# A change to a kernel

A Trainium2 kernel in Tile for eight cores. Each change is traced through the code before it is run; then its result is given, and at the end why.

## The inputs

From the reference program:

~~~python
D_MODEL = 1024
BATCH = 1
SEQ = 256
DEPTH = 1
N_META = 16
LEAD = 128
N_PAD = LEAD - N_META
M_HEADS = 4
M_HEAD_DIM = D_MODEL // M_HEADS
M_INNER = M_HEADS * M_HEAD_DIM
CONV_W = 4
CHUNK = 64
F_BIAS_LO = 3.0
F_BIAS_HI = 6.0
A_HEADS = 8
A_HEAD_DIM = D_MODEL // (2 * A_HEADS)
A_VDIM = 2 * A_HEAD_DIM
A_INNER = A_HEADS * A_VDIM
Q_BLOCK = 128
N_EXPERTS = 16
N_GROUPS = 4
EXPERTS_PER_GROUP = N_EXPERTS // N_GROUPS
TOP_K = 2
D_EXPERT = D_MODEL
DN_ALPHA = (2 * DEPTH) ** 0.25
DN_BETA = (8 * DEPTH) ** -0.25
LN_EPS = 1e-5
NEG = -1e30
SPLITS = (M_INNER, M_INNER, M_HEADS, M_HEADS, A_INNER, A_INNER, A_INNER, D_MODEL, D_MODEL)
D_IN = 7176
kernel_name = 'hybrid_mlstm_diffattn_groupmoe_block'
~~~

The reference program's inputs, by name, type and shape, before any split over the cores:

~~~text
x: bfloat16 [1, 256, 1024]
meta_tokens: bfloat16 [16, 1024]
ln_in_g: bfloat16 [1024]
ln_in_b: bfloat16 [1024]
w_in: bfloat16 [1, 1024, 7176]
conv_w: bfloat16 [1, 4, 1024]
conv_b: bfloat16 [1, 1024]
wq_m: bfloat16 [1, 4, 256, 256]
wk_m: bfloat16 [1, 4, 256, 256]
wv_m: bfloat16 [1, 4, 256, 256]
b_i: bfloat16 [1, 4]
b_f: bfloat16 [1, 4]
m_norm_g: bfloat16 [1, 1024]
lam_q1: bfloat16 [1, 64]
lam_k1: bfloat16 [1, 64]
lam_q2: bfloat16 [1, 64]
lam_k2: bfloat16 [1, 64]
a_norm_g: bfloat16 [1, 128]
w_branch_m: bfloat16 [1, 1024, 1024]
w_branch_a: bfloat16 [1, 1024, 1024]
w_out: bfloat16 [1, 1024, 1024]
ln1_g: bfloat16 [1, 1024]
ln1_b: bfloat16 [1, 1024]
ln2_g: bfloat16 [1, 1024]
ln2_b: bfloat16 [1, 1024]
w_router: bfloat16 [1024, 16]
router_bias: bfloat16 [16]
w_gate_e: bfloat16 [1, 16, 1024, 1024]
w_up_e: bfloat16 [1, 16, 1024, 1024]
w_down_e: bfloat16 [1, 16, 1024, 1024]
~~~

## The kernel

This version passes the check below.

~~~python
import concourse.bass as bass
from concourse import mybir
BF, H, F = mybir.dt.bfloat16, mybir.dt.float16, mybir.dt.float32
AF = mybir.ActivationFunctionType
OP = mybir.AluOpType
AX = mybir.AxisListType
CORES = ("core_a", "core_b", "hbm")
HEADS = ("core_a", "core_b")
G8 = [list(range(8))]
ALPHA = 2.0 ** 0.25
EPS = 1e-5
CAP = 64
LAM0 = 0.8 - 0.6
NEG = -1e30
DEPTH = 4
HOLD = {16: "ya", 17: "ym", 22: "part", 28: "h1", 30: "wt"}
def input_shard_spec():
    return {
        "conv_w": (None, None, HEADS),
        "conv_b": (None, HEADS),
        "wq_m": (None, HEADS, None, None),
        "wk_m": (None, HEADS, None, None),
        "wv_m": (None, HEADS, None, None),
        "b_i": (None, HEADS),
        "b_f": (None, HEADS),
        "m_norm_g": (None, HEADS),
        "w_branch_m": (None, None, CORES),
        "w_branch_a": (None, None, CORES),
        "w_out": (None, CORES, None),
        "w_gate_e": (None, CORES, None, None),
        "w_up_e": (None, CORES, None, None),
        "w_down_e": (None, CORES, None, None),
    }
def kernel(tc, ins, outs):
    nc = tc.nc
    pid = nc.partition_id()
    V, S, T, P, Y = nc.vector, nc.scalar, nc.tensor, nc.gpsimd, nc.sync
    TOK = ((0, 0, 16), (1, 16, 128), (2, 144, 128))
    with tc.sbuf_pool(name="sb", bufs=1) as sb, tc.psum_pool(name="ps", bufs=8) as ps, tc.manual_schedule():
        def bank(name, dt=F):
            return ps.tile([128, 512] if dt == F else [128, 1024], dt, name=name, tag="bank")
        def tl(name, shape, dt=F, tag=None):
            return sb.tile([128, *shape], dt, name=name, tag=tag or name)
        def warm(n, width=128):
            wb = bank("wb")
            for _ in range(n):
                T.matmul(wb[:, :width], lhsT=ones16[:, :128], rhs=ones16[:, :width], start=True, stop=True)
        sync = mybir.DependencyInfo(mybir.DependencyClass.Sync, mybir.DependencyReason.DATA)
        def after(inst, dep):
            tc.add_manual_dep(inst.ins, dep.ins.name, sync, reason="load order")
        win = ins["w_in"][0]
        def wload(name, n, start):
            t = tl(name, [8, n], BF, tag=name)
            Y.dma_start(out=t[:], in_=win[:, bass.ds(start, n)].rearrange("(k p) n -> p k n", p=128))
            return t
        ones16 = tl("ones16", [272], H)
        V.memset(ones16[:], 1.0)
        prow = sb.tile([16, 128], BF, name="prow")
        prow2 = sb.tile([16, 128], BF, name="prow2")
        V.memset(prow2[:], 0.0)
        xt = tl("xt", [2, 1024], BF, tag="xt")
        x3 = ins["x"][0].rearrange("(t p) d -> p t d", p=128)
        for c in range(2):
            Y.dma_start(out=xt[:, 0, c * 512 : c * 512 + 512], in_=x3[:, 0, c * 512 : c * 512 + 512])
        Y.dma_start(out=xt[:, 1], in_=x3[:, 1])
        S.preload_act_table_set("natural_log_exp_and_others")
        xme = tl("xme", [128], BF)
        S.dma_start(out=xme[:], in_=ins["meta_tokens"].rearrange("i (k d) -> (i k) d", k=8))
        S.dma_start(out=prow[0:8], in_=ins["ln_in_g"][:].rearrange("(k p) -> k p", p=128))
        S.dma_start(out=prow[8:16], in_=ins["ln_in_b"][:].rearrange("(k p) -> k p", p=128))
        I32 = mybir.dt.int32
        iof, io8, io32 = tl("iof", [128], H), tl("io8", [128], H), tl("io32", [128], H)
        pin, pii, pcl = tl("pin", [1], I32), tl("pii", [2], I32), tl("pcl", [3])
        kw = dict(allow_small_or_imprecise_dtypes=True)
        P.iota(pin[:], [[0, 1]], base=0, channel_multiplier=1)
        P.iota(iof[:], [[1, 128]], base=0, channel_multiplier=0, **kw)
        P.iota(io8[:], [[1, 16], [0, 8]], base=0, channel_multiplier=0, **kw)
        P.iota(io32[:], [[0, 4], [1, 32]], base=0, channel_multiplier=0, **kw)
        io4 = sb.tile([4, 128], H, name="io4")
        P.iota(io4[:], [[1, 4], [0, 32]], base=0, channel_multiplier=0, **kw)
        V.tensor_scalar(pii[:, 0:1], pin[:], 3, None, OP.logical_shift_right)
        V.tensor_scalar(pii[:, 1:2], pin[:], 31, None, OP.bitwise_and)
        V.tensor_copy(out=pcl[:, 0:1], in_=pin[:])
        V.tensor_copy(out=pcl[:, 1:3], in_=pii[:])
        id16t, tri = tl("id16", [128], H), tl("tri", [272], H)
        id16 = id16t[:]
        V.tensor_scalar(id16, iof[:], pcl[:, 0:1], None, OP.is_equal)
        a48s = tl("a48s", [256])
        V.tensor_scalar(a48s[:, 128:256], io8[:], pcl[:, 1:2], 0.125, OP.is_equal, OP.mult)
        idb = tl("idb", [128], BF)
        V.tensor_copy(out=idb[:], in_=id16)
        m3 = tl("m3", [384], BF)
        maskt = tl("maskt", [128], BF)
        maskd = maskt[:]
        iota1 = tl("iota1", [CAP], H)
        sel4 = sb.tile([4, 128], BF, name="sel4")
        bif = sb.tile([1, 2], BF, name="bif")
        P.dma_start(out=bif[:, 0:1], in_=ins["b_i"][:, :])
        P.dma_start(out=bif[:, 1:2], in_=ins["b_f"][:, :])
        P.dma_start(out=prow2[0:8], in_=ins["conv_w"][0].rearrange("t (j p) -> (t j) p", p=128))
        P.dma_start(out=prow2[10:11], in_=ins["a_norm_g"][:, :])
        head, half = pid // 2, pid % 2
        wxm = wload("wxm", 256, head * 256)
        w8 = tl("w8", [8, 8], BF)
        Y.dma_start(out=w8[:], in_=win[:, 2048:2056].rearrange("(k p) n -> p k n", p=128))
        wva = tl("wva", [8, 130], BF)
        Y.dma_start(
            out=wva[:, :, 0:128],
            in_=win[:, bass.ds(pid * 128 + 4104, 128)].rearrange("(k p) n -> p k n", p=128),
        )
        wka = wload("wka", 128, pid * 128 + 3080)
        wqa = wload("wqa", 128, pid * 128 + 2056)
        def hload(name):
            t = tl(name, [2, 256], BF)
            Y.dma_start(out=t[:], in_=ins[name][0, 0].rearrange("(i p) e -> p i e", p=128))
            return t
        wk, wq, wv = hload("wk_m"), hload("wq_m"), hload("wv_m")
        wo = wload("wo", 256, head * 256 + 1024)
        wga = wload("wga", 128, pid * 128 + 5128)
        wgb = wload("wgb", 128, pid * 128 + 6152)
        wba = tl("wba", [8, 128], BF)
        Y.dma_start(out=wba[:], in_=ins["w_branch_a"][0].rearrange("(p k) n -> p k n", p=128))
        wbm = tl("wbm", [8, 128], BF)
        Y.dma_start(out=wbm[:].rearrange("p (m j) n -> p m (j n)", j=2), in_=ins["w_branch_m"][0].rearrange("(m p j) n -> p m (j n)", p=128, j=2))
        wout = tl("wout", [1024], BF)
        chunks = [Y.dma_start(out=wout[:], in_=ins["w_out"][0])]
        we = {nm: [tl(f"{nm}{e}", [8, 1024], BF) for e in range(2)] for nm in ("w_gate_e", "w_up_e", "w_down_e")}
        held = {}
        def chunk(out, in_):
            d = Y.dma_start(out=out, in_=in_)
            n = len(chunks)
            if n in HOLD:
                held[HOLD[n]] = d
            if len(chunks) >= DEPTH:
                after(d, chunks[-DEPTH])
            chunks.append(d)
        for e in range(2):
            for nm in ("w_gate_e", "w_up_e"):
                for k in range(8):
                    chunk(we[nm][e][:, k], ins[nm][0, e, k * 128 : k * 128 + 128])
        for c0, n in ((0, 512), (512, 256), (768, 256)):
            ks = 1024 // n
            for k in range(0, 8, ks):
                for e in range(2):
                    chunk(
                        we["w_down_e"][e][:, k : k + ks, c0 : c0 + n],
                        ins["w_down_e"][0, e, k * 128 : (k + ks) * 128, c0 : c0 + n].rearrange(
                            "(k p) n -> p k n", p=128
                        ),
                    )
        epst = tl("epst", [1])
        V.memset(epst[:], EPS)
        epsr = sb.tile([1, 131], F, name="epsr")
        V.memset(epsr[:, 0:128], 1.0)
        V.memset(epsr[:, 128:129], 0.0)
        V.memset(epsr[:, 129:130], EPS)
        V.memset(epsr[:, 130:131], 0.0)
        mh = tl("mh", [4])
        V.memset(mh[:], -0.5)
        zer = tl("zer", [272])
        zt = tl("zt", [3, 2])
        V.memset(zt[:], 0.0)
        nb2 = tl("nb2", [3, 2])
        V.memset(nb2[:], 0.0)
        xm = tl("xm", [2, 275], H)
        V.memset(xm[:, :, 0:3], 0.0)
        vm = tl("vm", [3, 257], H)
        V.memset(vm[:, :, 256:257], 1.0)
        sel = tl("sel", [1024], BF)
        def prsqrt(out, var, n, scale=1.0):
            ve = tl(out.tensor.name + "_ve", [4])
            V.tensor_scalar(ve[:, :n], var, scale, EPS, OP.mult, OP.add)
            P.tensor_tensor(out, ve[:, :n], mh[:, :n], OP.pow)
        def arsqrt(out, var):
            S.activation(out, var, AF.Ln, bias=epst[:])
            S.activation(out, out, AF.Exp, scale=-0.5)
        cbrow = sb.tile([1, 256], BF, name="cbrow")
        ea = tl("ea", [8, 256], H, tag="ea")
        em = tl("em", [8, 256], H, tag="em")
        comb = tl("comb", [2, 16])
        xn = tl("xn", [2, 1024], H, tag="xn")
        xnm = tl("xnm", [128], H)
        st = tl("st", [2, 6])
        mv = tl("mv", [2])
        rs0 = tl("rs0", [1])
        warm(38)
        for c in range(2):
            V.bn_stats(st[:, c], xt[:, 0, c * 512 : c * 512 + 512])
        V.bn_aggr(mv[:], st[:].rearrange("p c s -> p (c s)"))
        prsqrt(rs0[:], mv[:, 1:2], 1)
        P.dma_start(out=cbrow[:], in_=ins["conv_b"][:, :])
        mgb, mgc = tl("mgb", [2], BF), tl("mgc", [2])
        P.dma_start(out=mgb[:], in_=ins["m_norm_g"][0].rearrange("(p j) -> p j", j=2))
        lamt = sb.tile([1, 4, 64], BF, name="lamt")
        for n, nm in enumerate(["lam_q1", "lam_k1", "lam_q2", "lam_k2"]):
            P.dma_start(out=lamt[:, n], in_=ins[nm][:, :])
        sx = tl("sx", [2])
        V.tensor_scalar(em[:, 0:4].rearrange("p a b -> p (a b)"), xt[:, 1], 1.0, 0.0, OP.mult, OP.add, accum_out=sx[:, 0:1])
        S.activation(xn[:, 1], xt[:, 1], AF.Square, accum_out=sx[:, 1:2])
        ms6, ms2 = tl("ms6", [6]), tl("ms2", [2])
        V.bn_stats(ms6[:], xme[:])
        pps = bank("pps", H)
        ppsb = pps[:].bitcast(BF)
        T.transpose(ppsb[:, :16], prow[:], idb[:16, :16])
        pcol = tl("pcol", [32])
        V.tensor_scalar(xn[:, 0], xt[:, 0], mv[:, 0:1], rs0[:], OP.subtract, OP.mult)
        m1x, nv1, rs1, mrs = tl("m1x", [2]), tl("nv1", [1]), tl("rs1", [1]), tl("mrs", [1])
        V.tensor_scalar(m1x[:], sx[:], 1.0 / 1024, None, OP.mult)
        V.scalar_tensor_tensor(nv1[:], m1x[:, 0:1], m1x[:, 0:1], m1x[:, 1:2], OP.mult, OP.subtract)
        V.tensor_copy(out=pcol[:, 0:16], in_=ppsb[:, :16])
        V.bn_aggr(ms2[:], ms6[:])
        V.scalar_tensor_tensor(ms2[:, 1:2], ms2[:, 0:1], ms2[:, 0:1], ms2[:, 1:2], OP.mult, OP.add)
        tps = [[bank(f"tp{k}", H) for k in range(4)], [bank(f"tq{k}", H) for k in range(2)]]
        hT = tl("hT", [8, 272], H)
        def hslot(k, t):
            n = 4 if t else 2
            return tps[t][k // n][:, (k % n) * 128 : (k % n) * 128 + 128]
        def evac(eng, k, t):
            dst = hT[:, k, 16 + t * 128 : 144 + t * 128]
            if eng is S:
                S.activation(dst, hslot(k, t), AF.Identity, bias=pcol[:, 8 + k : 9 + k], scale=pcol[:, k : k + 1])
            else:
                V.tensor_scalar(dst, hslot(k, t), pcol[:, k : k + 1], pcol[:, 8 + k : 9 + k], OP.mult, OP.add)
        for k in (0, 4, 1, 5, 2, 6, 3, 7):
            T.transpose(hslot(k, 0), xn[:, 0, k * 128 : k * 128 + 128], id16)
        mp = bank("mp")
        T.matmul(mp[:, :2], lhsT=a48s[:, 128:256], rhs=ms2[:], start=True, stop=True)
        warm(20)
        T.transpose(ppsb[:, 16:32], prow2[:], idb[:16, :16])
        S.activation(rs1[:], nv1[:], AF.Ln, bias=epst[:], scale=-1.0)
        S.activation(rs1[:], rs1[:], AF.Exp, scale=-0.5)
        evac(V, 0, 0)
        V.tensor_scalar(xn[:, 1], xt[:, 1], m1x[:, 0:1], rs1[:], OP.subtract, OP.mult)
        evac(V, 1, 0)
        mm2, mvv = tl("mm2", [2]), tl("mvv", [1])
        V.tensor_copy(out=mm2[:], in_=mp[:, :2])
        V.scalar_tensor_tensor(mvv[:], mm2[:, 0:1], mm2[:, 0:1], mm2[:, 1:2], OP.mult, OP.subtract)
        for k in (2, 3):
            evac(V, k, 0)
        for k in (4, 5):
            evac(S, k, 0)
        S.activation(mrs[:], mvv[:], AF.Ln, bias=epst[:], scale=-1.0)
        S.activation(mrs[:], mrs[:], AF.Exp, scale=-0.5)
        V.tensor_scalar(xnm[:], xme[:], mm2[:, 0:1], mrs[:], OP.subtract, OP.mult)
        for k in (6, 7):
            evac(S, k, 0)
        for k in (4, 5, 6, 7, 0, 1, 2, 3):
            T.transpose(hslot(k, 1), xn[:, 1, k * 128 : k * 128 + 128], id16)
        warm(6)
        mt = bank("mt", H)
        T.transpose(mt[:, :128], xnm[:], id16)
        warm(18)
        for k in (0, 1, 2, 3):
            evac(V, k, 1)
        for k in (4, 5, 6, 7):
            evac(S, k, 1)
        mtv = mt[:, :128].rearrange("p (i k) -> p k i", k=8)
        hm = tl("hm", [8, 16])
        V.tensor_tensor(hm[:], mtv, pcol[:, 0:8].unsqueeze(2).to_broadcast([128, 8, 16]), OP.mult)
        V.tensor_tensor(hT[:, :, 0:16], hm[:], pcol[:, 8:16].unsqueeze(2).to_broadcast([128, 8, 16]), OP.add)
        cc1 = tc.collective(replica_groups=G8, shared_outs=[ea[:].rearrange("p k f -> p (k f)"), em[:]], sems=2)
        cc = cc1.__enter__()
        V.tensor_copy(
            out=wva[:, :, 128:130],
            in_=w8[:].rearrange("p k (g h) -> p k g h", g=2)[:, :, :, bass.ds(head, 1)].rearrange("p k g h -> p k (g h)"),
        )
        P.tensor_copy(out=mgc[:], in_=mgb[:])
        hTo = tl("hTo", [8, 128], H)
        P.tensor_copy(out=hTo[:], in_=hT[:, :, bass.ds(half * 128 + 16, 128)])
        wr = tl("wr", [8, 16], BF)
        P.dma_start(out=wr[:].rearrange("p (k j) n -> p k (j n)", j=2), in_=ins["w_router"][:, :].rearrange("(k p j) n -> p k (j n)", p=128, j=2))
        rb = sb.tile([32, 16], BF, name="rb")
        P.dma_start(out=rb[:], in_=ins["router_bias"][:].unsqueeze(0).to_broadcast([32, 16]))
        lnrow = sb.tile([4, 4, 256], BF, name="lnrow")
        for n, nm in enumerate(["ln1_g", "ln1_b", "ln2_g", "ln2_b"]):
            src = ins[nm]
            src = src[:] if len(src.shape) == 1 else src[0]
            P.dma_start(out=lnrow[:, n], in_=src.rearrange("(q f) -> q f", q=4))
        P.memset(sel[:], 0.0)
        P.tensor_scalar(a48s[:, 0:128], io32[:], pcl[:, 2:3], 0.25, OP.is_equal, OP.mult)
        P.tensor_scalar(iota1[:], iof[:, :CAP], 1.0, None, OP.add)
        lnp = tl("lnp", [4, 256], BF, tag="wo")
        s4a = tl("s4a", [8, 256], H, tag="xt")
        tok = tl("tok", [2, 1024], H, tag="xn")
        xps = []
        for j in range(2):
            xp = bank("xp")
            for k in range(8):
                T.matmul(xp[:, :272], lhsT=wxm[:, k, j * 128 : j * 128 + 128], rhs=hT[:, k], start=k == 0, stop=k == 7)
            (V.tensor_copy if j else S.copy)(out=xm[:, j, 3:275], in_=xp[:, :272])
        bb = bank("bb")
        bifb = tl("bifb", [2])
        T.matmul(bb[:, 0:2], lhsT=ones16[0:1, :128], rhs=bif[:], start=True, stop=True)
        V.tensor_copy(out=bifb[:], in_=bb[:, 0:2])
        va = tl("va", [3, 128], H)
        for t, o, n in TOK:
            vp = bank("vp")
            for k in range(8):
                T.matmul(vp[:n, :130], lhsT=hT[:, k, o : o + n], rhs=wva[:, k], start=k == 0, stop=k == 7)
            V.tensor_tensor(zt[:n, t], vp[:n, 128:130], bifb[:n], OP.add)
            if t == 0:
                V.memset(zer[:], 0.0)
                V.tensor_scalar(tri[:, 0:128], iof[:], pcl[:, 0:1], None, OP.is_ge)
                V.memset(tri[:, 128:272], 1.0)
            if t == 1:
                V.tensor_scalar(maskd, iof[:], pcl[:, 0:1], NEG, OP.is_gt, OP.mult)
                V.memset(m3[:, 0:128], NEG)
                V.tensor_scalar(m3[:, 128:256], iof[:], pcl[:, 0:1], NEG, OP.is_lt, OP.mult)
                V.memset(m3[:, 256:384], 0.0)
            if t == 2:
                zabs, zmin = tl("zabs", [3]), tl("zmin", [3])
                V.scalar_tensor_tensor(zabs[:], zt[:, :, 1], -1.0, zt[:, :, 1], OP.mult, OP.min)
                V.tensor_scalar(zmin[:], zt[:, :, 1], 0.0, None, OP.min)
                ez, lz = tl("ez", [3]), tl("lz", [3])
                S.activation(ez[:], zabs[:], AF.Exp)
                S.activation(lz[:], ez[:], AF.Ln, bias=1.0)
            S.copy(out=va[:n, t], in_=vp[:n, :128])
        gates = tl("gates", [2, 3])
        V.tensor_copy(out=gates[:, 0], in_=zt[:, :, 0])
        V.tensor_tensor(gates[:, 1], lz[:], zmin[:], OP.subtract)
        ghl = tl("ghl", [2, 2, 3], H)
        V.tensor_copy(out=ghl[:, 0], in_=gates[:])
        V.tensor_tensor(ghl[:, 1], gates[:], ghl[:, 0], OP.subtract)
        S.preload_act_table_set("exp_and_others")
        kap = bank("kap")
        for k in range(8):
            T.matmul(kap[:, :272], lhsT=wka[:, k], rhs=hT[:, k], start=k == 0, stop=k == 7)
        qaT = tl("qaT", [256], H)
        kaT = tl("kaT", [272], H)
        V.tensor_copy(out=kaT[:], in_=kap[:, :272])
        lp, lsum = sb.tile([1, 2, 64], F, name="lp"), sb.tile([1, 2], F, name="lsum")
        lex, nl1, nlam = sb.tile([1, 2], F, name="lex"), sb.tile([1, 1], F, name="nl1"), tl("nlam", [1])
        for z in range(2):
            V.tensor_tensor_reduce(lp[:, z], lamt[:, 2 * z], lamt[:, 2 * z + 1], 1.0, 0.0, OP.mult, OP.add, lsum[:, z : z + 1])
        S.activation(lex[:], lsum[:], AF.Exp)
        V.scalar_tensor_tensor(nl1[:], lex[:, 1:2], -LAM0, lex[:, 0:1], OP.add, OP.subtract)
        V.tensor_copy(out=pcol[:, 16:32], in_=ppsb[:, 16:32])
        dw = tl("dw", [8, 128], BF)
        for n in range(8):
            V.tensor_scalar(dw[:, n], idb[:], pcol[:, 16 + n : 17 + n], None, OP.mult)
        qap = bank("qap")
        for k in range(8):
            T.matmul(qap[:, :256], lhsT=wqa[:, k], rhs=hT[:, k, 16:272], start=k == 0, stop=k == 7)
        S.mul(qaT[:], qap[:, :256], 0.125)
        gbc = bank("gbc")
        gcol = bank("gcol")
        first = True
        for t, o, n in TOK:
            for z in range(2):
                T.matmul(
                    gbc[:, o:272], lhsT=ghl[:n, z, 1, t : t + 1].to_broadcast([n, 128]), rhs=tri[:n, 0 : 272 - o],
                    start=first, stop=False, skip_group_check=True,
                )
                first = False
                T.matmul(
                    gbc[:, o : o + n], lhsT=ghl[:n, z, 0, t : t + 1].to_broadcast([n, 128]), rhs=id16[:n, :n],
                    start=False, stop=t == 2 and z == 1, skip_group_check=True,
                )
        for t, o, n in TOK:
            for t2, o2, n2 in TOK[: t + 1]:
                lt = tri[:n2, 0:n] if t2 == t else tri[:n2, 128 : 128 + n]
                T.matmul(gcol[:n, 2 * t : 2 * t + 2], lhsT=lt, rhs=ghl[:n2, :, 1, t2], start=t2 == 0, stop=t2 == t)
        xc = tl("xc", [2, 272], H)
        cps = []
        def conv(j):
            cp = bank("cp")
            for tap in range(4):
                T.matmul(cp[:, :272], lhsT=dw[:, tap * 2 + j], rhs=xm[:, j, tap : tap + 272], start=tap == 0, stop=False)
            T.matmul(cp[:, :272], lhsT=cbrow[:, j * 128 : j * 128 + 128], rhs=ones16[0:1, :], start=False, stop=True)
            th = tl(f"th{j}", [272])
            S.activation(th[:], cp[:, :272], AF.Tanh, scale=0.5)
            cps.append((cp, th))
        def silu(j):
            cp, th = cps[j]
            V.scalar_tensor_tensor(xc[:, j], th[:], 1.0, cp[:, :272], OP.add, OP.mult)
        att, sss = [], []
        def scores(t):
            L = 144 + 128 * t
            nm, ax, sm = tl(f"nm{t}", [2]), tl(f"ax{t}", [2, 272], H), tl(f"sm{t}", [2])
            for z in range(2):
                s_ = bank("s_")
                T.matmul(
                    s_[:, :L], lhsT=qaT[z * 64 : z * 64 + 64, t * 128 : t * 128 + 128], rhs=kaT[z * 64 : z * 64 + 64, :L],
                    start=True, stop=False, skip_group_check=True,
                )
                T.matmul(s_[:, L - 128 : L], lhsT=idb[:], rhs=maskd, start=False, stop=True, skip_group_check=True)
                V.tensor_reduce(nm[:, z : z + 1], s_[:, :L], AX.X, OP.max, negate=True)
                sss.append(s_)
            att.append((ax, sm, nm))
        def exps(t):
            L = 144 + 128 * t
            ax, sm, nm = att[t]
            for z in range(2):
                S.activation(ax[:, z, :L], sss[2 * t + z][:, :L], AF.Exp, bias=nm[:, z : z + 1], accum_out=sm[:, z : z + 1])
        nbc = tl("nbc", [272])
        V.tensor_tensor_scan(nbc[:], gbc[:, :272], zer[:], 0.0, OP.max, OP.add)
        ET = tl("ET", [3, 128])
        nlp = bank("nlp")
        T.matmul(nlp[:, 0:1], lhsT=epsr[:, 0:128], rhs=nl1[:], start=True, stop=True)
        scores(0)
        V.tensor_copy(out=nlam[:], in_=nlp[:, 0:1])
        V.tensor_copy(out=nb2[:16, 0], in_=gcol[:16, 0:2])
        V.tensor_copy(out=nb2[:, 1:3].rearrange("p a b -> p (a b)"), in_=gcol[:, 2:6])
        nB = tl("nB", [3])
        V.tensor_tensor(nB[:], nb2[:, :, 0], nb2[:, :, 1], OP.add)
        Gc = tl("Gc", [3])
        V.tensor_tensor(Gc[:], nB[:], gates[:, 0], OP.add)
        nown = tl("nown", [128])
        V.tensor_copy(out=nown[:], in_=nbc[:, bass.ds(half * 128 + 16, 128)])
        earg = tl("earg", [2, 128])
        V.tensor_tensor(
            earg[:],
            m3[:, bass.ds(half * 128, 256)].rearrange("p (a b) -> p a b", a=2),
            nown[:].unsqueeze(1).to_broadcast([128, 2, 128]),
            OP.subtract,
        )
        V.tensor_scalar(sel4[:], io4[:], pcl[:4, 0:1], None, OP.is_equal)
        conv(0)
        exps(0)
        conv(1)
        silu(0)
        S.activation(ET[:16, 0], nown[:16], AF.Exp, bias=Gc[:16, 0:1], scale=-1.0)
        S.activation(ET[:, 1], earg[:, 1], AF.Exp, bias=Gc[:, 1:2])
        S.activation(ET[:, 2], earg[:, 0], AF.Exp, bias=Gc[:, 2:3])
        silu(1)
        xco = tl("xco", [2, 128], H)
        V.tensor_copy(out=xco[:], in_=xc[:, :, bass.ds(half * 128 + 16, 128)])
        scores(1)
        kT = tl("kT", [2, 272], H)
        qT = tl("qT", [2, 128], H)
        qp = bank("qp")
        kps = []
        for j in range(2):
            kp = bank("kp")
            for i in range(2):
                T.matmul(kp[:, :272], lhsT=wk[:, i, j * 128 : j * 128 + 128], rhs=xc[:, i], start=i == 0, stop=i == 1)
            kps.append(kp)
        for j in range(2):
            for i in range(2):
                T.matmul(
                    qp[:, j * 128 : j * 128 + 128], lhsT=wq[:, i, j * 128 : j * 128 + 128], rhs=xco[:, i],
                    start=i == 0, stop=i == 1,
                )
        S.mul(kT[:, 0], kps[0][:, :272], 0.5 / 16)
        S.mul(kT[:, 1], kps[1][:, :272], 0.5 / 16)
        V.tensor_scalar(qT[:].rearrange("p a b -> p (a b)"), qp[:, :256], 0.5, None, OP.mult)
        exps(1)
        junk, ncol, nBo, emn = tl("junk", [128]), tl("ncol", [1]), tl("nBo", [1]), tl("emn", [1])
        dgs = []
        def diag(t):
            rc = tl(f"rc{t}", [2])
            V.reciprocal(rc[:], att[t][1][:])
            dg = tl(f"dg{t}", [2, 128], H)
            V.tensor_scalar(dg[:, 0], id16, rc[:, 0:1], None, OP.mult)
            V.tensor_scalar(dg[:, 1], id16, rc[:, 1:2], nlam[:], OP.mult, OP.mult)
            dgs.append(dg)
        ats = []
        def weights_t(t):
            at = tl(f"at{t}", [3, 128], H)
            ap_, am_ = bank("ap"), bank("am")
            for kt, o, n in TOK[: t + 2]:
                for z in range(2):
                    dst = ap_[:, kt * 128 - 128 : kt * 128] if kt else am_[:16, :128]
                    T.matmul(
                        dst, lhsT=att[t][0][:, z, o : o + n], rhs=dgs[t][:, z],
                        start=z == 0, stop=z == 1,
                    )
            V.tensor_copy(out=at[:16, 0], in_=am_[:16, 0:128])
            S.copy(out=at[:, 1 : t + 2].rearrange("p a b -> p (a b)"), in_=ap_[:, : 128 * (t + 1)])
            ats.append(at)
        oa, osq, orow = tl("oa", [128]), tl("osq", [2]), tl("orow", [2, 128], H)
        ops = []
        def attend(t):
            o_ = bank("o_")
            for kt, o, n in TOK[: t + 2]:
                T.matmul(o_[:, :128], lhsT=ats[t][:n, kt], rhs=va[:n, kt], start=kt == 0, stop=kt == t + 1)
            S.activation(oa[:], o_[:, :128], AF.Square, accum_out=osq[:, t : t + 1])
            V.tensor_copy(out=orow[:, t], in_=o_[:, :128])
            if t:
                ors = tl("ors", [2])
                prsqrt(ors[:], osq[:], 2, scale=1.0 / 128)
                ops.extend([ors[:, 0:1], ors[:, 1:2]])
        vps = []
        for t, o, n in TOK:
            vp = bank("vmp")
            for i in range(2):
                T.matmul(vp[:n, :256], lhsT=xm[:, i, 3 + o : 3 + o + n], rhs=wv[:, i], start=i == 0, stop=i == 1)
            vps.append(vp)
        sp = bank("sp")
        for t, o, n in TOK:
            for j in range(2):
                T.matmul(sp[:n, t * 128 : t * 128 + 128], lhsT=kT[:, j, o : o + n], rhs=qT[:, j], start=j == 0, stop=j == 1)
        diag(0)
        for t, o, n in TOK:
            (V.tensor_copy if t == 1 else S.copy)(out=vm[:n, t, :256], in_=vps[t][:n, :256])
        diag(1)
        WT = tl("WT", [3, 128], H)
        V.tensor_tensor(WT[:16, 0], sp[:16, 0:128], ET[:16, 0], OP.mult)
        V.tensor_tensor(WT[:, 1:3].rearrange("p a b -> p (a b)"), sp[:, 128:384], ET[:, 1:3].rearrange("p a b -> p (a b)"), OP.mult)
        weights_t(0)
        weights_t(1)
        V.tensor_tensor_reduce(junk[:], nown[:], id16, 1.0, 0.0, OP.mult, OP.add, ncol[:])
        V.tensor_copy(out=nBo[:], in_=nB[:, bass.ds(half + 1, 1)])
        np_ = bank("num")
        for t, o, n in TOK:
            T.matmul(np_[:, :257], lhsT=WT[:n, t], rhs=vm[:n, t], start=t == 0, stop=t == 2)
        u, ust, umv, dn, urs = tl("u", [256]), tl("ust", [6]), tl("umv", [2]), tl("dn", [1]), tl("urs", [1])
        V.tensor_copy(out=dn[:], in_=np_[:, 256:257])
        V.scalar_tensor_tensor(dn[:], dn[:], -1.0, dn[:], OP.mult, OP.max)
        attend(0)
        S.activation(emn[:], ncol[:], AF.Exp, bias=nBo[:], scale=-1.0)
        attend(1)
        op_ = bank("op")
        for k in range(8):
            T.matmul(op_[:, :256], lhsT=hTo[:, k], rhs=wo[:, k], start=k == 0, stop=k == 7)
        to = tl("to", [256])
        S.activation(to[:], op_[:, :256], AF.Tanh, scale=0.5)
        tg = tl("tg", [2, 256])
        def gate_mm(w):
            gp = bank("gp")
            for k in range(8):
                T.matmul(gp[:, :256], lhsT=w[:, k], rhs=hT[:, k, 16:272], start=k == 0, stop=k == 7)
            return gp
        def gate_act(z, gp):
            S.activation(tg[:, z], gp[:, :256], AF.Tanh, scale=0.5)
        yaT = tl("yaT", [256], H)
        ytp = [bank("yap"), bank("yap")]
        dgo = tl("dgo", [2, 128], H)
        gpb = gate_mm(wgb)
        V.tensor_scalar(dn[:], dn[:], emn[:], 2.0 * EPS**0.5, OP.max, OP.mult)
        V.scalar_tensor_tensor(u[:], to[:], 1.0, np_[:, :256], OP.add, OP.mult)
        for t in range(2):
            V.tensor_scalar(dgo[:, t], id16, ops[t], 1.0 - LAM0, OP.mult, OP.mult)
            T.matmul(ytp[t][:, :128], lhsT=orow[:, t], rhs=dgo[:, t], start=True, stop=True)
        V.bn_stats(ust[:], u[:])
        V.tensor_scalar(yaT[:, 0:128], ytp[0][:, :128], pcol[:, 26:27], None, OP.mult)
        after(held["ya"], S.mul(yaT[:, 128:256], ytp[1][:, :128], pcol[:, 26:27]))
        V.bn_aggr(umv[:], ust[:])
        V.scalar_tensor_tensor(dn[:], dn[:], dn[:], umv[:, 1:2], OP.mult, OP.add)
        gate_act(1, gpb)
        gate_act(0, gate_mm(wga))
        eaf = ea[:].rearrange("p k f -> p (k f)")
        inc = cc.remote_dma_broadcast_einops(
            eaf, yaT[:], remote_sem=cc.sems[0], repeat="R (i u) f -> S (R i) (u f)", sizes=dict(i=16, u=8)
        )
        cc.wait_inc(cc.sems[0], inc, acquire=[eaf])
        P.tensor_tensor(urs[:], dn[:], mh[:, 0:1], OP.pow)
        warm(2, 256)
        for n in range(2):
            lnb = bank("lnb")
            T.matmul(
                lnb[:], lhsT=sel4[:], rhs=lnrow[:, 2 * n : 2 * n + 2].rearrange("p a b -> p (a b)"), start=True, stop=True
            )
            S.copy(out=lnp[:, 2 * n : 2 * n + 2].rearrange("p a b -> p (a b)"), in_=lnb[:])
        ym = tl("ym", [256], H)
        V.tensor_scalar(ym[:], u[:], umv[:, 0:1], urs[:], OP.subtract, OP.mult)
        ymT = tl("ymT", [256], H)
        tp = bank("ymp", H)
        for j in range(2):
            T.transpose(tp[:, j * 128 : j * 128 + 128], ym[:, j::2], id16)
        for j in range(2):
            ymt_op = V.tensor_scalar(
                ymT[:, j * 128 : j * 128 + 128], tp[:, j * 128 : j * 128 + 128], mgc[:, j : j + 1], None, OP.mult
            )
        after(held["ym"], ymt_op)
        inc = cc.remote_dma_broadcast_einops(em[:], ymT[:], remote_sem=cc.sems[1], repeat="R p f -> S p R f")
        cc.wait_inc(cc.sems[1], inc, acquire=[em[:]])
        cc1.__exit__(None, None, None)
        V.tensor_copy(out=sel[:, bass.ds(pid * 128, 128)], in_=idb[:])
        hc = tl("hc", [256], H)
        V.tensor_scalar(hc[:], hT[:, bass.ds(pid, 1), 16:272].rearrange("p a b -> p (a b)"), 2.0 * ALPHA, None, OP.mult)
        pa = bank("pa")
        for k in range(8):
            T.matmul(pa[:, :256], lhsT=wba[:, k], rhs=ea[:, k], start=k == 0, stop=k == 7)
        m2 = tl("m2", [256])
        V.scalar_tensor_tensor(m2[:], tg[:, 1], 1.0, pa[:, :256], OP.add, OP.mult)
        wps = []
        for t in range(2):
            for c in range(2):
                wp = bank("wp")
                T.matmul(wp[:], lhsT=hc[:, t * 128 : t * 128 + 128], rhs=sel[:, c * 512 : c * 512 + 512], start=True, stop=False)
                wps.append(wp)
        pms = [bank("pm"), bank("pm")]
        for t in range(2):
            for k in range(8):
                m, j = k // 2, k % 2
                T.matmul(
                    pms[t][:, :128], lhsT=wbm[:, k], rhs=em[:, 2 * m + t, j * 128 : j * 128 + 128], start=k == 0, stop=k == 7
                )
        m1 = tl("m1", [256])
        mg = tl("mg", [256], H)
        part = tl("part", [2, 1024], H, tag="part")
        cc2 = tc.collective(replica_groups=G8, shared_outs=[s4a[:]], sems=1)
        cc = cc2.__enter__()
        tss = [slice(0, 128), slice(128, 256)]
        for t, ts in enumerate(tss):
            V.scalar_tensor_tensor(m1[:, ts], tg[:, 0, ts], 1.0, pms[t][:, :128], OP.add, OP.mult)
            V.tensor_tensor(mg[:, ts], m1[:, ts], m2[:, ts], OP.add)
        for c in range(2):
            cs = slice(c * 512, c * 512 + 512)
            for t, ts in enumerate(tss):
                wp = wps[t * 2 + c]
                T.matmul(wp[:], lhsT=mg[:, ts], rhs=wout[:, cs], start=False, stop=True)
                if t:
                    part_op = S.mul(part[:, t, cs], wp[:], 0.5)
                else:
                    V.tensor_scalar(part[:, t, cs], wp[:], 0.5, None, OP.mult)
        after(held["part"], part_op)
        def a2a(dst, src, q, sem):
            return cc.remote_dma_broadcast_einops(
                dst[q * 32 : q * 32 + 32], src[:, :, q * 256 : q * 256 + 256], remote_sem=sem,
                rearrange="R (S i) t f -> S (t i) R f", sizes=dict(S=8, i=16),
            )
        def agt(dst, src, q, sem):
            return cc.remote_dma_broadcast_einops(
                dst[:, :, q * 256 : q * 256 + 256], src[q * 32 : q * 32 + 32], remote_sem=sem,
                repeat="R (t i) f -> S (R i) t f", sizes=dict(i=16, t=2),
            )
        inc = sum(a2a(s4a, part, n, cc.sems[0]) for n in range(4))
        cc.wait_inc(cc.sems[0], inc, acquire=[s4a[:]])
        cc2.__exit__(None, None, None)
        warm(16, 256)
        def ln4(r, g, b, nm, outs_):
            q = bank(nm + "q")
            T.matmul(q[:, :3], lhsT=epsr[:, 0:128], rhs=epsr[:, 128:131], start=True, stop=False)
            s6, m2_ = tl(nm + "s6", [6]), tl(nm + "m2", [3])
            V.bn_stats(s6[:], r)
            V.bn_aggr(m2_[:, 0:2], s6[:])
            V.tensor_scalar(m2_[:, 2:3], m2_[:, 0:1], -1.0, None, OP.mult)
            V.scalar_tensor_tensor(m2_[:, 1:2], m2_[:, 0:1], m2_[:, 0:1], m2_[:, 1:2], OP.mult, OP.add)
            warm(4, 256)
            T.matmul(q[:, :3], lhsT=a48s[:, 0:128], rhs=m2_[:], start=False, stop=True)
            ve, r4 = tl(nm + "ve", [1]), tl(nm + "r4", [1])
            V.tensor_scalar(ve[:], q[:, 2:3], q[:, 0:1], q[:, 1:2], OP.mult, OP.add)
            P.tensor_tensor(r4[:], ve[:], mh[:, 0:1], OP.pow)
            y = tl(nm + "y", [256])
            V.scalar_tensor_tensor(y[:], r, q[:, 0:1], g, OP.subtract, OP.mult)
            for o in outs_:
                last = V.scalar_tensor_tensor(o, y[:], r4[:], b, OP.mult, OP.add)
            return last
        cc3 = tc.collective(replica_groups=G8, shared_outs=[tok[:].rearrange("p t d -> p (t d)"), comb[:]], sems=2)
        cc = cc3.__enter__()
        sa = bank("sa")
        for r in range(8):
            T.matmul(sa[:, :256], lhsT=id16, rhs=s4a[:, r], start=r == 0, stop=r == 7)
        h1h = tl("h1h", [256], H)
        after(held["h1"], ln4(sa[:, :256], lnp[:, 0], lnp[:, 1], "l1", [h1h[:]]))
        inc = sum(agt(tok, h1h, n, cc.sems[0]) for n in range(4))
        cc.wait_inc(cc.sems[0], inc, acquire=[tok[:].rearrange("p t d -> p (t d)")])
        warm(8, 256)
        h1T = tl("h1T", [2, 128], H)
        hp = bank("h1p", H)
        for f in range(2):
            T.transpose(hp[:, f * 128 : f * 128 + 128], h1h[:, f::2], id16)
        V.tensor_copy(out=h1T[:].rearrange("p a b -> p (a b)"), in_=hp[:, :256])
        lgb = bank("lgp")
        lgp = lgb[:32, :16]
        for k in range(8):
            T.matmul(lgp, lhsT=h1T[:, k % 2, (k // 2) * 32 : (k // 2) * 32 + 32], rhs=wr[:, k], start=k == 0, stop=k == 7)
        warm(20, 256)
        def small(nm, *shape):
            return sb.tile([32, *shape], F, name=nm)
        mx = small("mx", 1)
        V.tensor_reduce(mx[:], lgp, AX.X, OP.max, negate=True)
        ex, sme = small("ex", 16), small("sme", 1)
        S.activation(ex[:], lgp, AF.Exp, bias=mx[:], accum_out=sme[:])
        rsel = small("rsel", 16)
        V.scalar_tensor_tensor(rsel[:], rb[:], sme[:], ex[:], OP.mult, OP.add)
        top, top2, gs, ing = small("top", 8), small("top2", 8), small("gs", 4), small("ing", 4)
        V.max(top[:], rsel[:])
        V.tensor_reduce(gs[:], rsel[:].rearrange("p (g e) -> p g e", e=4), AX.X, OP.max)
        V.tensor_scalar(ing[:], gs[:], top[:, 0:1], NEG, OP.is_lt, OP.mult)
        V.tensor_tensor(
            rsel[:].rearrange("p (g e) -> p g e", e=4), rsel[:].rearrange("p (g e) -> p g e", e=4),
            ing[:].unsqueeze(2).to_broadcast([32, 4, 4]), OP.add,
        )
        V.max(top2[:], rsel[:])
        wt, ws, cm = small("wt", 16), small("ws", 1), small("cm", 16)
        after(held["wt"], V.scalar_tensor_tensor(wt[:], rsel[:], top2[:, 1:2], ex[:], OP.is_ge, OP.mult, accum_out=ws[:]))
        V.reciprocal(ws[:], ws[:])
        V.tensor_scalar(cm[:], wt[:], ws[:], None, OP.mult)
        inc = cc.remote_dma_broadcast_einops(
            comb[:], cm[:], remote_sem=cc.sems[1], repeat="R (t i) d -> S (R i) t d", sizes=dict(t=2, i=16)
        )
        cc.wait_inc(cc.sems[1], inc, acquire=[comb[:]])
        cc3.__exit__(None, None, None)
        S.preload_act_table_set("silu_and_others")
        mk = tl("mk", [2, 2], H)
        V.tensor_scalar(mk[:], comb[:, :, bass.ds(pid * 2, 2)], 0.0, None, OP.is_gt)
        cown = tl("cown", [2, 2])
        V.tensor_copy(out=cown[:], in_=comb[:, :, bass.ds(pid * 2, 2)])
        pp = bank("pp")
        T.matmul(pp[:, 0:2], lhsT=tri[:, :128], rhs=mk[:, 0], start=True, stop=True)
        T.matmul(pp[:, 2:4], lhsT=ones16[:, :128], rhs=mk[:, 0], start=True, stop=False)
        T.matmul(pp[:, 2:4], lhsT=tri[:, :128], rhs=mk[:, 1], start=False, stop=True)
        T.matmul(pp[:, 4:6], lhsT=ones16[:, :128], rhs=mk[:, 0], start=True, stop=False)
        T.matmul(pp[:, 4:6], lhsT=ones16[:, :128], rhs=mk[:, 1], start=False, stop=True)
        warm(5, 256)
        mk4 = tl("mk4", [4])
        V.tensor_copy(out=mk4[:], in_=mk[:].rearrange("p t e -> p (t e)"))
        oh = tl("oh", [2, 2, CAP], H)
        pw = tl("pw", [2, 2, CAP], H)
        for t in range(2):
            for e in range(2):
                n = 2 * t + e
                V.tensor_scalar(oh[:, t, e], iota1[:], pp[:, n : n + 1], mk4[:, n : n + 1], OP.is_equal, OP.mult)
        xg = tl("xg", [8, 128], H, tag="wga")
        def gather(xg, oh):
            for g in range(4):
                xp = bank("xgp")
                for k2 in range(2):
                    k = g * 2 + k2
                    for t in range(2):
                        T.matmul(
                            xp[:, k2 * 128 : k2 * 128 + 128], lhsT=tok[:, t, k * 128 : k * 128 + 128],
                            rhs=oh[:, t].rearrange("p a b -> p (a b)"), start=t == 0, stop=t == 1,
                        )
                (V.tensor_copy if g % 2 else S.copy)(
                    out=xg[:, g * 2 : g * 2 + 2].rearrange("p a b -> p (a b)"), in_=xp[:, :256]
                )
        gather(xg, oh)
        pos2 = tl("pos2", [4])
        cnt = sb.tile([1, 1], mybir.dt.int32, name="cnt")
        V.tensor_tensor(pos2[:], pp[:, :4], mk4[:], OP.mult)
        V.tensor_reduce(cnt[:], pp[0:1, 4:6], AX.X, OP.max)
        for t in range(2):
            for e in range(2):
                V.tensor_scalar(pw[:, t, e], oh[:, t, e], cown[:, t, e : e + 1], None, OP.mult)
        ah1 = tl("ah1", [256], H)
        V.tensor_scalar(ah1[:], h1h[:], ALPHA, None, OP.mult)
        hx = tl("hx", [2, 8, CAP], H, tag="wqa")
        pwT = tl("pwT", [256], H)
        def transpose_pw(pwT, pw):
            tp = bank("pwp", H)
            for t in range(2):
                T.transpose(tp[:, t * 128 : t * 128 + 128], pw[:, t].rearrange("p a b -> p (a b)"), id16)
            V.tensor_copy(out=pwT[:], in_=tp[:, :256])
        def gate_up(hx, xg, e, mid=None):
            gp = bank("gp_")
            ups = [bank("up_"), bank("up_")]
            for k in range(8):
                for j in range(8):
                    T.matmul(
                        gp[:, j * CAP : j * CAP + CAP], lhsT=we["w_gate_e"][e][:, k, j * 128 : j * 128 + 128],
                        rhs=xg[:, k, e * CAP : e * CAP + CAP],
                        start=k == 0 and j == 0, stop=k == 7 and j == 7, skip_group_check=True,
                    )
            for z in range(2):
                for k in range(8):
                    for j in range(4):
                        T.matmul(
                            ups[z][:, j * CAP : j * CAP + CAP],
                            lhsT=we["w_up_e"][e][:, k, (z * 4 + j) * 128 : (z * 4 + j) * 128 + 128],
                            rhs=xg[:, k, e * CAP : e * CAP + CAP],
                            start=k == 0 and j == 0, stop=k == 7 and j == 3, skip_group_check=True,
                        )
                if z == 0 and mid:
                    mid()
            sg = tl(f"sg{e}", [512], F, tag="sg")
            S.activation(sg[:], gp[:], AF.Silu)
            hf = hx[:, e].rearrange("p a b -> p (a b)")
            for z in range(2):
                V.tensor_tensor(hf[:, z * 256 : z * 256 + 256], sg[:, z * 256 : z * 256 + 256], ups[z][:, :256], OP.mult)
        gate_up(hx, xg, 0, lambda: transpose_pw(pwT, pw))
        gate_up(hx, xg, 1)
        ovf = tl("ovf", [2, 1024], H, tag="wxm")
        P.memset(ovf[:].rearrange("p t d -> p (t d)"), 0.0)
        oh2, pw2 = tl("oh2", [2, 2, CAP], H, tag="wk_m"), tl("pw2", [2, 2, CAP], H, tag="wq_m")
        xg2, hx2, pwT2 = tl("xg2", [8, 128], H, tag="wka"), tl("hx2", [2, 8, CAP], H, tag="wva"), tl("pwT2", [256], H, tag="wv_m")
        hrow = tl("hrow", [512], H, tag="kT")
        sg2 = tl("sg2", [512], F, tag="sg")
        def more():
            with tc.If(many > CAP), tc.For_i(1, (many + CAP - 1) // CAP):
                V.tensor_scalar(pos2[:], pos2[:], float(-CAP), None, OP.add)
                for t in range(2):
                    for e in range(2):
                        V.tensor_scalar(oh2[:, t, e], iota1[:], pos2[:, 2 * t + e : 2 * t + e + 1], None, OP.is_equal)
                        V.tensor_scalar(pw2[:, t, e], oh2[:, t, e], cown[:, t, e : e + 1], None, OP.mult)
                gather(xg2, oh2)
                transpose_pw(pwT2, pw2)
                for f in range(2):
                    fs = slice(f * 512, f * 512 + 512)
                    pg, pu = bank("pg"), bank("pu")
                    for pt, nm in ((pg, "w_gate_e"), (pu, "w_up_e")):
                        for k in range(8):
                            for e in range(2):
                                T.matmul(
                                    pt[e * CAP : e * CAP + CAP, :], lhsT=xg2[:, k, e * CAP : e * CAP + CAP],
                                    rhs=we[nm][e][:, k, fs], start=k == 0, stop=k == 7,
                                )
                    S.activation(sg2[:], pg[:], AF.Silu)
                    V.tensor_tensor(hrow[:], sg2[:], pu[:], OP.mult)
                    tp = bank("hxp", H)
                    for j in range(4):
                        T.transpose(tp[:, j * 128 : j * 128 + 128], hrow[:, j * 128 : j * 128 + 128], id16)
                    V.tensor_copy(
                        out=hx2[:, :, f * 4 : f * 4 + 4],
                        in_=tp[:, :512].rearrange("p (j e s) -> p e j s", j=4, e=2),
                    )
                for c in range(2):
                    yp2 = bank("yp2")
                    for j in range(8):
                        for e in range(2):
                            T.matmul(
                                yp2[e * CAP : e * CAP + CAP, :], lhsT=hx2[:, e, j],
                                rhs=we["w_down_e"][e][:, j, c * 512 : c * 512 + 512], start=j == 0, stop=j == 7,
                            )
                    S.copy(out=hrow[:], in_=yp2[:])
                    for t in range(2):
                        wp = bank("wp3")
                        T.matmul(wp[:], lhsT=pwT2[:, t * 128 : t * 128 + 128], rhs=hrow[:], start=True, stop=True)
                        V.tensor_tensor(ovf[:, t, c * 512 : c * 512 + 512], ovf[:, t, c * 512 : c * 512 + 512], wp[:], OP.add)
        ye = tl("ye", [1024], H, tag="wgb")
        part2 = tl("part2", [2, 1024], H, tag="part")
        s4b = tl("s4b", [8, 256], H, tag="ea")
        cc4 = tc.collective(replica_groups=G8, shared_outs=[s4b[:]], sems=1)
        cc = cc4.__enter__()
        pieces = [slice(0, 512), slice(512, 768), slice(768, 1024)]
        yps = [bank("yp") for _ in pieces]
        both = [(j, e) for j in range(8) for e in range(2)]
        skew = [(n - 3 * e, e) for n in range(11) for e in (1, 0) if 0 <= n - 3 * e < 8]
        def down(c, js):
            n = pieces[c].stop - pieces[c].start
            for j, e in js:
                T.matmul(
                    yps[c][e * CAP : e * CAP + CAP, :n], lhsT=hx[:, e, j],
                    rhs=we["w_down_e"][e][:, j, pieces[c]], start=j == 0, stop=j == 7,
                )
            if (7, 1) in js:
                S.copy(out=ye[:, pieces[c]], in_=yps[c][:, :n])
        def scatter(c):
            cs, n = pieces[c], pieces[c].stop - pieces[c].start
            wp = [bank("wp2"), bank("wp2")]
            if c:
                T.matmul(wp[1][:, :n], lhsT=id16, rhs=ovf[:, 1, cs], start=True, stop=False)
            for t in range(2):
                T.matmul(wp[t][:, :n], lhsT=pwT[:, t * 128 : t * 128 + 128], rhs=ye[:, cs], start=t == 0 or c == 0, stop=True)
            V.tensor_tensor(part2[:, 0, cs], wp[0][:, :n], ovf[:, 0, cs], OP.add)
            if c:
                S.copy(out=part2[:, 1, cs], in_=wp[1][:, :n])
            else:
                V.tensor_tensor(part2[:, 1, cs], wp[1][:, :n], ovf[:, 1, cs], OP.add)
        down(0, skew[:9])
        many = nc.values_load(
            cnt[:], min_val=0, max_val=256,
            skip_runtime_bounds_check_because="a count of the 256 tokens",
        )
        down(0, skew[9:])
        more()
        down(1, both)
        scatter(0)
        down(2, both)
        scatter(1)
        scatter(2)
        sb2 = bank("sb2")
        T.matmul(sb2[:, :256], lhsT=id16, rhs=ah1[:], start=True, stop=False)
        inc = sum(a2a(s4b, part2, q, cc.sems[0]) for q in range(4))
        cc.wait_inc(cc.sems[0], inc, acquire=[s4b[:]])
        cc4.__exit__(None, None, None)
        warm(12, 256)
        for r in range(8):
            T.matmul(sb2[:, :256], lhsT=id16, rhs=s4b[:, r], start=False, stop=r == 7)
        res = tl("res", [2, 1024], BF, tag="em")
        cc5 = tc.collective(replica_groups=G8, shared_outs=[res[:].rearrange("p t d -> p (t d)")], sems=2)
        cc = cc5.__enter__()
        fo = tl("fo", [256], BF)
        ln4(sb2[:, :256], lnp[:, 2], lnp[:, 3], "l2", [fo[:]])
        for c in range(2):
            inc = sum(agt(res, fo, q, cc.sems[c]) for q in (2 * c, 2 * c + 1))
            cc.wait_inc(cc.sems[c], inc, acquire=[res[:, :, c * 512 : c * 512 + 512]])
        cc5.__exit__(None, None, None)
        ov = outs[0][0].rearrange("(t p) d -> p t d", p=128)
        for c, eng in ((0, Y), (1, S)):
            eng.dma_start(out=ov[:, :, c * 512 : c * 512 + 512], in_=res[:, :, c * 512 : c * 512 + 512])
~~~

## The check

Each version is built for the chip and then run in the instruction-level simulator with its race detector on. The run must end, and the outputs must be finite and agree with the reference within bounds. A version can fail by a data race, a semaphore race, a deadlock, NaN or inf, wrong values, a read of memory that it has not written, or a refusal by the build. The simulator fills memory that was never written with NaN and refuses most reads of bytes that still belong to an earlier tile. Tile gives a tile its slot at its first write; tiles of one tag take their slots in the order in which the code first writes them, while other ready work may be reordered; a deadlock over slots is found when the kernel is built.

## Change 1, to the kernel above

~~~diff
--- before.py
+++ after.py
@@ -826,8 +826,8 @@
                     yps[c][e * CAP : e * CAP + CAP, :n], lhsT=hx[:, e, j],
                     rhs=we["w_down_e"][e][:, j, pieces[c]], start=j == 0, stop=j == 7,
                 )
-            if (7, 1) in js:
-                S.copy(out=ye[:, pieces[c]], in_=yps[c][:, :n])
+        def ycopy(c):
+            S.copy(out=ye[:, pieces[c]], in_=yps[c][:, : pieces[c].stop - pieces[c].start])
         def scatter(c):
             cs, n = pieces[c], pieces[c].stop - pieces[c].start
             wp = [bank("wp2"), bank("wp2")]
@@ -847,9 +847,12 @@
         )
         down(0, skew[9:])
         more()
+        ycopy(0)
         down(1, both)
+        ycopy(1)
         scatter(0)
         down(2, both)
+        ycopy(2)
         scatter(1)
         scatter(2)
         sb2 = bank("sb2")
~~~

### Trace

1. Hunks in order.
 - Hunk 1: the conditional `S.copy` leaves `down` and becomes `ycopy(c)`. It reads `yps[c]` (PSUM, tag "bank", 8 slots) and writes `ye[:, pieces[c]]` (SBUF, tag "wgb").
 - Hunk 2: `ycopy(0)` goes after `more()`, `ycopy(1)` after `down(1, both)`, and `ycopy(2)` after `down(2, both)`. No semaphore or shape is named.

2. Shape of the copy. The old form used `n = pieces[c].stop - pieces[c].start`, and the new form writes the same expression inline: 512 for c=0, 256 for c=1, 256 for c=2. Each width fits a 512-column fp32 bank. The operands are unchanged: ScalarE reads fp32 PSUM and writes fp16 SBUF. `ycopy` closes over `ye`, `yps` and `pieces`, all bound before its first call. Legal.

3. Where did the old copies stand? `skew` runs n=0..10: n=0,1,2 give e=0 only (3 entries), n=3..7 give both (10), and n=8,9,10 give e=1 only (3), so 16 in all. `(7, 1)` comes at n=10, the last entry, inside `skew[9:]`. The old c=0 copy therefore sat at the end of `down(0, skew[9:])`, before `more()`. For `both`, `(7, 1)` is also last, so the copies for c=1 and c=2 were issued straight after the matmuls of `down(1)` and `down(2)`. The new calls stand at those same points. Only the c=0 copy really moves: it crosses `more()`.

4. Is `yps[0]` complete when it is copied? After trip (7,1) both halves, partitions 0..63 and 64..127, have 8 matmuls each, with `start=j == 0` and `stop=j == 7`. Nothing between there and `ycopy(0)` names `yps[0]`. The TensorE-to-ScalarE dependency is tracked on the tile, so the semaphore is generated wherever the copy stands. The full 128 x 512 area is written, so no unwritten bytes are read.

5. Does a bank held over the loop starve or deadlock `more()`? One of 8 slots stays with `yps[0]`. `yps[1]` and `yps[2]` take no slot yet, since their first writes are in later `down` calls. `pp` is finished by `pos2` and the `cnt` reduce; the `gp_` and `ups` banks are finished by Silu and the multiplies; `pwp` by its copy. That leaves 7 for the body.

6. Body by hand. `gather` takes 4 `xgp` banks, each copied out by V or S. `transpose_pw` takes 1, copied out by V. For f=0: `pg` and `pu`, both read before `hxp`, which is then copied out; so 3 at most. f=1 is the same. For c=0: `yp2`, copied by S, then `wp3` twice, each read by V's add. c=1 is the same. Even `gather` plus `transpose_pw` with nothing yet released is 5, and `pg` and `pu` make 7. Any later request waits on a reader written earlier in the body, never on `ycopy(0)`.

7. Could slots instead rotate strictly, so that the eighth body tile demands the slot of `yps[0]`? Slots come from a free pool. The printed code also shows it: `pps` is first written before six `tp`/`tq` banks, `mp` and many later banks (`wb`, `mt`, `xp`, `vp`, `kap`), yet its last read, `V.tensor_copy(out=pcol[:, 16:32], in_=ppsb[:, 16:32])`, comes after `kap`. Strict rotation would stick there. A long-held bank is skipped.

8. Can the loop overwrite the held bank or collide with it? A live tile keeps its whole bank, and the body's tiles sit in the other seven. The Trainium skill's PSUM page says a collision needs the same bank and quadrant, and that `first_mm` clears bits only within its own bank. Neither reaches `yps[0]`.

9. When `many` is at most 64, the If is skipped. The producers of `yps[0]` are all outside it, so the wait does not depend on the branch. `pwT` and `hx` likewise have producers before the If and readers after it.

10. Is `ye` ready for its readers? `scatter(0)` reads `ye[:, 0:512]` after `ycopy(0)`; `scatter(1)` and `scatter(2)` follow `ycopy(1)` and `ycopy(2)`. The first write of `ye` now falls after the loop. Its slot's former owner `wgb` was last read by `gate_mm(wgb)`, far earlier, and the body uses neither. Copy needs no particular activation set, being filler in every set.

11. After the loop, `yps[0]` is freed by `ycopy(0)`. Then `yps[1]`, two `wp2` banks, `yps[2]`, four more `wp2` and `sb2` follow, each `wp2` read in its own `scatter`. The demand is as before.

12. Weighing: no fault was found. The riskiest access is the read of `yps[0]` after a dynamic loop that recycles the same tag. It is closed by the peak demand of step 6 and the free-pool evidence of step 7. The forecast is a pass, with only a lost overlap of the copy.

Verdict before the run: it passes the check (chance of passing: 86 in 100).

### Result

The version deadlocked.

~~~text
concourse.bass_interp.DeadlockException: Deadlock detected!
Tile xgp_1448 (needed by I-1406, BassTileConditionalBlock from kernel.py::773) is waiting for a slot of tag 'bank' of pool 'ps' (bufs=8); only 1 of that tag's slots is held (by yp_1380), but this control-flow block can't start until as many are free as its body uses.
If the tiles on a line above must be live at the same time, raise bufs= for their tag or give some of them another tag.
Core 0, ins I-1608, InstTensorCopy from kernel.py::830 deadlocked waiting for instruction I-1406, BassTileConditionalBlock from kernel.py::773 to start in instruction I-1608
Core 0, ins I-1609, InstMatmult from kernel.py::825 deadlocked waiting for instruction I-1606, InstMatmult from kernel.py::811 to start in instruction I-1609
Core 0, ins I-1609, InstMatmult from kernel.py::825 deadlocked waiting for instruction I-1406, BassTileConditionalBlock from kernel.py::773 to start in instruction I-1609
Core 0, ins I-1610, InstMatmult from kernel.py::825 deadlocked waiting for instruction I-1606, InstMatmult from kernel.py::811 to start in instruction I-1610
Core 0, ins I-1610, InstMatmult from kernel.py::825 deadlocked waiting for instruction I-1609, InstMatmult from kernel.py::825 to start in instruction I-1610
Core 0, ins I-1611, InstMatmult from kernel.py::825 deadlocked waiting for instruction I-1610, InstMatmult from kernel.py::825 to start in instruction I-1611
Core 0, ins I-1612, InstMatmult from kernel.py::825 deadlocked waiting for instruction I-1611, Inst
~~~

## Why change 1 failed

Another version passed the same check. Against the failing version (the hunks that bear on the fault; 2 others are left out):

~~~diff
--- before.py
+++ after.py
@@ -705,9 +705,9 @@
                 n = 2 * t + e
                 V.tensor_scalar(oh[:, t, e], iota1[:], pp[:, n : n + 1], mk4[:, n : n + 1], OP.is_equal, OP.mult)
         xg = tl("xg", [8, 128], H, tag="wga")
-        def gather(xg, oh):
+        def gather(xg, oh, banks=()):
             for g in range(4):
-                xp = bank("xgp")
+                xp = banks[g] if banks else bank("xgp")
                 for k2 in range(2):
                     k = g * 2 + k2
                     for t in range(2):
@@ -730,8 +730,7 @@
         V.tensor_scalar(ah1[:], h1h[:], ALPHA, None, OP.mult)
         hx = tl("hx", [2, 8, CAP], H, tag="wqa")
         pwT = tl("pwT", [256], H)
-        def transpose_pw(pwT, pw):
-            tp = bank("pwp", H)
+        def transpose_pw(pwT, pw, tp):
             for t in range(2):
                 T.transpose(tp[:, t * 128 : t * 128 + 128], pw[:, t].rearrange("p a b -> p (a b)"), id16)
             V.tensor_copy(out=pwT[:], in_=tp[:, :256])
@@ -769,6 +768,8 @@
         xg2, hx2, pwT2 = tl("xg2", [8, 128], H, tag="wka"), tl("hx2", [2, 8, CAP], H, tag="wva"), tl("pwT2", [256], H, tag="wv_m")
         hrow = tl("hrow", [512], H, tag="kT")
         sg2 = tl("sg2", [512], F, tag="sg")
+        yps = [bank("yp") for _ in range(3)]
+        lb = [bank("lb") for _ in range(4)]
         def more():
             with tc.If(many > CAP), tc.For_i(1, (many + CAP - 1) // CAP):
                 V.tensor_scalar(pos2[:], pos2[:], float(-CAP), None, OP.add)
@@ -776,11 +777,11 @@
                     for e in range(2):
                         V.tensor_scalar(oh2[:, t, e], iota1[:], pos2[:, 2 * t + e : 2 * t + e + 1], None, OP.is_equal)
                         V.tensor_scalar(pw2[:, t, e], oh2[:, t, e], cown[:, t, e : e + 1], None, OP.mult)
-                gather(xg2, oh2)
-                transpose_pw(pwT2, pw2)
+                gather(xg2, oh2, lb)
+                transpose_pw(pwT2, pw2, lb[0][:].bitcast(H))
                 for f in range(2):
                     fs = slice(f * 512, f * 512 + 512)
-                    pg, pu = bank("pg"), bank("pu")
+                    pg, pu = lb[1], lb[2]
                     for pt, nm in ((pg, "w_gate_e"), (pu, "w_up_e")):
                         for k in range(8):
                             for e in range(2):
@@ -790,7 +791,7 @@
                                 )
                     S.activation(sg2[:], pg[:], AF.Silu)
                     V.tensor_tensor(hrow[:], sg2[:], pu[:], OP.mult)
-                    tp = bank("hxp", H)
+                    tp = lb[3][:].bitcast(H)
                     for j in range(4):
                         T.transpose(tp[:, j * 128 : j * 128 + 128], hrow[:, j * 128 : j * 128 + 128], id16)
                     V.tensor_copy(
@@ -798,7 +799,7 @@
                         in_=tp[:, :512].rearrange("p (j e s) -> p e j s", j=4, e=2),
                     )
                 for c in range(2):
-                    yp2 = bank("yp2")
+                    yp2 = lb[c]
                     for j in range(8):
                         for e in range(2):
                             T.matmul(
@@ -807,7 +808,7 @@
                             )
                     S.copy(out=hrow[:], in_=yp2[:])
                     for t in range(2):
-                        wp = bank("wp3")
+                        wp = lb[2 + t]
                         T.matmul(wp[:], lhsT=pwT2[:, t * 128 : t * 128 + 128], rhs=hrow[:], start=True, stop=True)
                         V.tensor_tensor(ovf[:, t, c * 512 : c * 512 + 512], ovf[:, t, c * 512 : c * 512 + 512], wp[:], OP.add)
         ye = tl("ye", [1024], H, tag="wgb")
~~~

The message decides this: a control-flow block "can't start until as many are free as its body uses". `more()` asks for the "bank" tag 17 times: four `xgp`, `pwp`, then `pg`, `pu`, `hxp` twice, then `yp2` and two `wp3` twice. The tag has 8 slots. One held slot, `yp_1380`, is enough to block the start, so the block's requirement is evidently all 8.

`down(0, ...)` writes `yps[0]` before `more()`. Its only reader, `ycopy(0)`, now comes after `more()`. Block I-1406 therefore waits for the slot of `yp_1380`, and that slot needs the copy I-1608, which waits for I-1406 to start. No data links the copy to the block, so the wait is likely engine order under `tc.manual_schedule()`. Later matmuls queue behind the block.

In the passing kernel the copy stood inside `down`, under `if (7, 1) in js`, ahead of `more()`, so the bank was released before the block started.

The repair creates `lb = [bank("lb") for _ in range(4)]` outside the block and has the body reuse those four for every request. Four plus the held `yp` is 5 of 8. `ycopy(0)` stays after `more()`, so the repair cures the demand.

On a chip. The build stops while the instructions are being ordered, so no program exists and nothing reaches a chip.

The trace in hindsight. Steps 5 and 6 went wrong. "That leaves 7 for the body" and "Any later request waits on a reader written earlier in the body, never on `ycopy(0)`" assume that the block takes slots one at a time and recycles them alongside a bank held outside. Peak liveness was counted, and the block's start condition was never asked about. An `If` is scheduled as a discrete unit. Totalling the `bank(...)` calls in `more()` gives 17 against `bufs=8`, which warned that the body could claim the whole tag.

Step 7's evidence from `pps` is straight-line code and says nothing of a block. Step 8, "the body's tiles sit in the other seven", falls with it. So does step 12, which holds the risk closed by steps 6 and 7 and forecasts a pass.

Step 9 shows that the producers do not depend on the branch, which is beside the point. The held slot's release lies behind the block, and the build meets that cycle whatever `many` is. Step 3 had noted the move across `more()` correctly, and the cycle follows from it.

To carry over. When a tile's last reader moves to after a Tile `If` or `For_i` block, check whether its slot is held when the block starts. Count the slots that the body uses of that tag as a demand due before the block starts, not as a peak inside it.
